# A change to a kernel

A Trainium2 kernel in raw Bass. Each change is traced through the code before it is run; then its result is given, and at the end why.

## The inputs

From the reference program:

~~~python
D_MODEL = 1024
BATCH = 1
SEQ = 512
DEPTH = 1
CHUNK = 64
N_META = 16
Q_BLOCK = 128
HEAD_DIM = 64
N_HEADS_FOX = 8
N_HEADS_SB = 8
WIDTH_FOX = N_HEADS_FOX * HEAD_DIM
WIDTH_SB = N_HEADS_SB * HEAD_DIM
D_FF = 2816
CONV_WIDTH = 3
EPS = 1e-6
SPLIT_SIZES = (WIDTH_FOX, WIDTH_FOX, WIDTH_FOX, N_HEADS_FOX,
               WIDTH_SB, WIDTH_SB, WIDTH_SB, D_MODEL, D_MODEL)
PROJ_WIDTH = sum(SPLIT_SIZES)
SPLIT_POINTS = tuple(sum(SPLIT_SIZES[:i + 1]) for i in range(len(SPLIT_SIZES) - 1))
PLE_DIM = 256
GLA_HEADS = 4
GLA_DK = 128
GLA_DV = 256
GLA_LOWRANK = 16
GLA_TAU = 16.0
GLA_CHUNK = 64
DSA_HEADS = 8
DSA_LATENT = 128
IDX_HEADS = 8
IDX_DIM = 64
TOPK_MAX = 256
REL_BUCKETS = 32
REL_MAX_DIST = 128
IN_SIZES = (
    GLA_HEADS * GLA_DK,
    GLA_HEADS * GLA_DK,
    GLA_HEADS * GLA_DV,
    GLA_HEADS * GLA_DV,
    GLA_LOWRANK,
    DSA_HEADS * DSA_LATENT,
    DSA_LATENT,
    IDX_HEADS * IDX_DIM,
    IDX_DIM,
    IDX_HEADS,
    2 * D_MODEL,
)
def setup_inputs(seed=0):
    out = dict(first_inputs(seed))
    for name, value in second_inputs(seed + 1).items():
        if name != "x":
            out[name + "_2"] = value
    return out
def setup_inputs(seed=0):
    import zlib
    import numpy as np
    out = dict(_drawn_inputs(seed))
    spreads = {}
    factors = {'conv_b': 3.174,
     'ffn1_norm_2': 4.269,
     'mix_norm_2': 2.676,
     'gla_alpha_b_2': 7.122,
     'gla_out_norm_2': 6.235,
     'ckv_norm_2': 8.0,
     'ffn2_norm_2': 5.075,
     'ple_norm_2': 8.0}
    for name, (base, spread) in spreads.items():
        noise = np.random.default_rng([zlib.crc32(name.encode()), seed]).standard_normal(out[name].shape)
        drawn = base * np.exp(spread * noise) if base else spread * noise
        out[name] = __import__('jax').numpy.asarray(drawn.astype(out[name].dtype))
    for name, factor in factors.items():
        out[name] = (out[name] * factor).astype(out[name].dtype)
    return out
~~~

## The kernel

This version passes the check below. Parts that the changes do not touch are left out, as marked.

~~~python
import math
from contextlib import ExitStack
import numpy as np
import concourse.bass as bass
from concourse import mybir
F32 = mybir.dt.float32
F32R = mybir.dt.float32r
I32 = mybir.dt.int32
ALU = mybir.AluOpType
ACT = mybir.ActivationFunctionType
AX = mybir.AxisListType
P = 128
D = 1024
KC = D // P
META = 16
SEQ = 512
T1 = SEQ + META
# ... lines 18 to 21 left out
HALF = 256
XROW = 576
BANK = 512
FF = 2816
FC = FF // P
EPS = 1e-6
NEG = -1e30
UT = 16
# ... lines 30 to 35 left out
U_WOUT = U_O + 4
U_UP = U_WOUT + 4
U_DOWN = U_UP + FC
U_END1 = U_DOWN + FC // 2
U_PLEP = U_END1
U_F1I = U_PLEP + 1
U_F1O = U_F1I + FC
U_GQK = U_F1O + FC // 2
U_GV = U_GQK + 4
# ... lines 45 to 55 left out
U_PLEG = U_F2O + FC // 2
U_END = U_PLEG + 4
(G_PRE, G_MIX, G_FFN, G_POST, G_F1, G_MIX2, G_GLA, G_F2, G_PLE, G_FIN) = range(0, 80, 8)
# ... lines 59 to 63 left out
C_N = C_BF + 1
# ... lines 65 to 90 left out
def chunk_pairs(w):
    v = w.reshape(2, P, KC, P).transpose(1, 2, 0, 3)
    return [np.ascontiguousarray(v).reshape(1, P, UT * P)]
# ... lines 94 to 100 left out
def columns(v):
    return np.asarray(v).reshape(-1, P).T
def layout(v):
    w = v["w_in"][0]
    units = std_units(w, run_of(0, 8)) + row_units(w, 1024)
    units += std_units(w, run_of(1544, 8)) + row_units(w, 2568)
# ... lines 107 to 113 stand in the diff
    units += pairs_up(v["ffn1_w_in_2"][0]) + down_units(v["ffn1_w_out_2"][0])
    w = v["mix_w_in_2"][0]
    units += std_units(w, run_of(0, 8)) + row_units(w, 1024) + row_units(w, 1536)
    blank = np.zeros((D, 24), np.float32)
    narrow = [w[:, 4112:4240], w[:, 4752:4824], blank, w[:, 3072:3088], blank[:, 0:16]]
    units += std_units(np.concatenate(narrow, axis=1), run_of(0, 2))
# ... lines 120 to 128 left out
    stream = np.concatenate(units)
# ... lines 130 to 135 left out
    cvec = np.concatenate([columns(a) for a in gains] + [columns(v["ckv_norm_2"][0]), columns(v["gla_alpha_b_2"][0])]
                          + [columns(v["conv_w"][0][t]) for t in range(3)] + [columns(v["conv_b"][0]), bf], axis=1)
    ident, masks, gmask, onehot = shape_constants()
    corners = [np.tile(m, (8, 1)) for m in (masks[0:META, P:P + META], masks[0:META, 2 * P:2 * P + META].T)]
    fw = np.concatenate([fw] + corners, axis=1)
    return {"wstream": stream, "h0": h0, "fw": fw, "cvec": cvec,
            "alpha_w": v["gla_alpha_w_2"][0], "rel_bias": v["rel_bias_2"],
            "p2": np.ascontiguousarray(v["p_2"][0, 0].T.reshape(2, P, SEQ).transpose(1, 0, 2)),
            "ident_c": ident, "masks_c": masks, "gmask_c": gmask, "onehot_c": onehot}
def build(nc, wstream, h0, fw, cvec, alpha_w, rel_bias, p2, ident_c, masks_c, gmask_c, onehot_c, out):
    n_units = wstream.shape[0]
    with ExitStack() as ctx:
        signals = {}
        def sig(name):
            if name not in signals:
                signals[name] = ctx.enter_context(nc.semaphore(name))
            return signals[name]
        place = {"at": 16512}
        def at(name, shape, dt=F32, offset=None):
            size = int(np.prod(shape[1:])) * 4
            if offset is None:
                offset = place["at"]
                place["at"] += (size + 31) // 32 * 32
            return nc.alloc_sbuf_tensor_at(name, list(shape), dt, offset=offset)
# ... lines 160 to 166 stand in the diff
        arena = place["at"]
        place["at"] += 2 * FC * SEQ * 4
        ident = at("ident", [P, P])
        masks_at = place["at"]
        masks = at("masks", [P, 3 * P + META])
        cv = at("cv", [P, C_N])
        per = at("per", [P, 48])
        small = per[:, 42:45]
        madd_tail = at("madd_tail", [P, META], F32R, offset=place["at"] - 4 * 48)
        madds_tail = at("madds_tail", [P, META], F32R, offset=place["at"] - 4 * 48 + 4 * META)
        ident_r = at("ident_r", [P, P], F32R)
        temp = place["at"]
        room = 229368 - temp
# ... lines 180 to 185 stand in the diff
        one_col = small[:, 0:1]
        neg_col = small[:, 1:2]
        eps_col = small[:, 2:3]
        half_col = per[:, 45:46]
        ps = ctx.enter_context(nc.psum_tensor("ps", [P, 8 * BANK], F32))
        regions = ps[:].rearrange("p (r c) -> p r c", c=2 * BANK)
        LO = BANK - HALF
        def chunks1(b, n=2):
            return regions[:, 2 * b:2 * b + n, LO:LO + TN]
        def bank(i, n=1):
            return ps[:, i * BANK:(i + n) * BANK]
# ... lines 197 to 213 left out
        fw0 = at("fw0", [P, KC * 8 + 2 * META], offset=temp + 4 * T1 + 64)
# ... lines 215 to 344 left out
        SBI = [None]
# ... lines 346 to 349 left out
        STAGE1 = [(0, 1), (2, 3), (4, 5), (0, 1), (2, 3), (4, 5), (6, 7), (0, 1), (2, 3)]
# ... lines 351 to 412 left out
        def stick_places(n, to):
            src = o_bank(n)
            head, i, _ = SBI[n][0]
# ... lines 416 to 422 left out
        def o_region(m, side):
            return ((0, 1), (3, 2))[m % 2][side]
        def gr_bank(c):
            return bank((3, 2, 7, 6)[c] if c < 4 else 7)
# ... lines 427 to 435 stand in the diff
            return bank(2 * (i % 2), 2)
        def glao_at(q):
            return (2, 3, 0, 2)[q]
        GR_IN_STEP = (1, 3, 3, 3, 3, 3, 2, 2, 2, 1, 1, 0, 0, 1, 1, 2, 2, 1, 1, 0, 0, 0, 1, 1, 1, 2, 2, 1, 0, 0, 0,
# ... lines 440 to 443 left out
        def gr_chunks_after(q):
            last = gr_tiles_by(q - 1) if q else UT - 1
            return [c for c in range(1, 8) if last < KC * (c + 1) <= gr_tiles_by(q)]
# ... lines 447 to 457 left out
        def norm_places(n):
            T, at_ = NORMS[n]
# ... lines 460 to 463 left out
        up0, f1, f2 = U_UP % 2, U_F1I % 2, U_F2I % 2
        NORMS = [(T1, 2), (TN, 2 * up0), (TN, 2 * (1 - up0)), (SEQ, 2 * (1 - f1)), (SEQ, 2 * (1 - f1) + 1),
# ... lines 466 to 476 left out
            return sum(6 if e in LAST_BY_PE else 7 for e in range(1, n))
        def hview(k):
            return h[:, k, META:T1]
# ... lines 480 to 489 stand in the diff
                    sp.dma_start(raw[b][:], wstream[bass.ds(i * 2 + b, 1)].rearrange("u p n -> (u p) n")
                                 ).then_inc(sig(f"raw_ready{b}"), 16)
            if n_units % 2:
                sp.wait_ge(sig("lo_done"), n_units - 2)
                sp.dma_start(raw[0][:], wstream[n_units - 1]).then_inc(sig("raw_ready0"), 16)
            for j, half in [(j + e, half) for j in (0, 2) for half in range(2) for e in range(2)]:
                cols = slice(half * BANK, (half + 1) * BANK)
                sp.wait_ge(sig("out_odd" if j % 2 else "out_even"), 2 * (j // 2) + half + 1)
                sp.dma_start(out[0, j * P:(j + 1) * P, cols], outb[j][:, cols]).then_inc(sig("stored"), 16)
            sp.wait_ge(sig("stored"), 128)
        @block.gpsimd
        def _(pool):
            def low_part(b, q, w=BANK):
# ... lines 503 to 519 stand in the diff
                    if u in HI_FIRST and q < 3:
                        pool.wait_ge(sig("hi_first"), 3 * HI_FIRST.index(u) + q + 1)
                    elif q == 0 or u in HI_FIRST:
                        pool.wait_ge(sig("hi_done"), u + 1)
                    for e in range(n):
                        ins = low_part(u % 2, q * n + e, w)
                    if q == 3:
                        ins.then_inc(sig("lo_done"), 1)
                    elif u in QUARTERED:
                        ins.then_inc(sig("lo_first"), 1)
            def low_pairs(first, last):
                with pool.Fori(first, last) as i:
                    for b in range(2):
                        pool.wait_ge(sig("hi_done"), i * 2 + (b + 1))
                        for q in range(3):
                            low_part(b, q)
                        low_part(b, 3).then_inc(sig("lo_done"), 1)
# ... lines 537 to 552 left out
        def _(act):
            step = Count(act, sig("act_step"))
            norms, roots = [1], [1]
            def weights_hi(b, pair, first=False):
# ... lines 557 to 559 left out
                nc.scalar.copy(whi[b][:], raw[b][:]).then_inc(sig("hi_done"), 1)
            def hi_of(u):
                if u < n_units:
                    weights_hi(u % 2, u // 2, u < 2)
            def hi_quarter(u, q):
                b, cols = u % 2, slice(q * BANK, (q + 1) * BANK)
# ... lines 566 to 569 left out
                if q == 3:
                    ins.then_inc(sig("hi_done"), 1)
            def hi_piece(u, q):
                b, cols = u % 2, slice(q * BANK, (q + 1) * BANK)
# ... lines 574 to 576 left out
                nc.scalar.copy(whi[b][:, cols], raw[b][:, cols]).then_inc(sig("hi_first" if q < 3 else "hi_done"), 1)
            def rsqrt_of(total, share):
# ... lines 579 to 581 left out
                nc.scalar.activation(y, total, ACT.Ln, bias=eps_col, scale=share).then_inc(sig("log_done"), 1)
                act.wait_ge(sig("log_done"), n + 1)
                nc.scalar.activation(y, y, ACT.Exp, scale=-0.5).then_inc(sig("root_done"), 1)
            def squares(view, T, wait_source, late):
# ... lines 586 to 598 left out
                total, _ = norm_places(n)
                rsqrt_of(total, 1.0 / D)
            def split_x(turn, x, T, next_weights):
                for k in range(KC):
                    act.wait_ge(sig("nt_ready"), turn * KC + k + 1)
                    nc.scalar.copy(x[:, k, 0:T], nt[k % 3][:, 0:T]).then_inc(sig("xhi_ready"), 1)
                    if k == 1:
                        hi_of(next_weights)
            def raw_x(gain, source, before, chunks=range(KC), view=hview, xh=x2hi, squared=sqa):
                for k in chunks:
                    act.wait_ge(sig(source), before(k))
                    nc.scalar.activation(xh[:, k, 0:view(k).shape[-1]], view(k), ACT.Copy,
                                         scale=cv[:, gain + k:gain + k + 1]).then_inc(sig("xhi_ready"), 1)
                    nc.scalar.activation(squared[:, k, :], view(k), ACT.Square).then_inc(sig("sq_done"), 1)
            def folded_root(n):
# ... lines 614 to 644 stand in the diff
            act.wait_ge(sig("half"), 1)
            nc.scalar.copy(qkf[:, 0, :], regions[:, STAGE1[0][0] // 2, LO:LO + T1]).then_inc(sig("q_raw"), 1)
            act.wait_ge(sig("total_done"), 1)
            nc.scalar.activation(rt[:], regions[:, 3, LO:LO + T1], ACT.Ln, bias=eps_col, scale=1.0 / D
                                 ).then_inc(sig("log_done"), 1)
            act.wait_ge(sig("log_done"), 1)
            nc.scalar.activation(rt[:], rt[:], ACT.Exp, scale=-0.5).then_inc(sig("root_done"), 1)
            hi_of(2)
# ... lines 653 to 656 left out
            hi_of(3)
            hi_of(4)
# ... lines 659 to 847 left out
            def hi_after_ple(q):
                u, cols = U_F1I + 1, slice(q * BANK, (q + 1) * BANK)
# ... lines 850 to 1156 left out
            for j in (1, 3):
                for half in range(2):
                    cols = slice(half * BANK, (half + 1) * BANK)
# ... lines 1160 to 1163 left out
        def _(dve):
            step = Count(dve, sig("dve_step"))
            norms, roots = [1], [1]
            vec = nc.vector
            def add_square(n, k):
                T, _ = NORMS[n]
# ... lines 1170 to 1174 left out
            def refined(total, share, done=None):
                n = roots[0]
                roots[0] += 1
                T = total.shape[-1]
                y, a = root[n % 2][:, 0:T], sum_place(T)
                m = root_m1[:] if T == TN else root_m[:, 0:T]
                dve.wait_ge(sig("log_done"), n + 1)
# ... lines 1182 to 1195 left out
            def norm():
                total, _ = norm_places(norms[0])
                norms[0] += 1
                return refined(total, 1.0 / D)
            def raw_low(gain, k, base, view=hview, xh=x2hi, xl=x2lo):
                T = view(k).shape[-1]
                dve.wait_ge(sig("xhi_ready"), base + k + 1)
                vec.scalar_tensor_tensor(out=xl[:, k, 0:T], in0=view(k), scalar=cv[:, gain + k:gain + k + 1],
                                         in1=xh[:, k, 0:T].bitcast(F32), op0=ALU.mult, op1=ALU.subtract
                                         ).then_inc(sig("x_ready"), 1)
# ... lines 1206 to 1221 left out
            def make_x(view, gain, T, base, xh, xl, scale, other):
                for k in range(KC + 1):
                    if k == 2:
                        other()
                    if k < KC:
                        if k >= 3:
                            dve.wait_ge(sig("x_ready"), base + k - 2)
# ... lines 1229 to 1231 left out
                    if k >= 1:
                        dve.wait_ge(sig("xhi_ready"), base + k)
                        vec.tensor_tensor(xl[:, k - 1, 0:T], nt[(k - 1) % 3][:, 0:T],
                                          xh[:, k - 1, 0:T].bitcast(F32), ALU.subtract
                                          ).then_inc(sig("x_ready"), 1)
            def add_normed(gain, T, first_token, base, mix, low):
                scale = norm()
                for k in range(KC):
                    if k >= 3:
                        dve.wait_ge(sig("res_ready"), base + k - 2)
                    step.up(vec.scalar_tensor_tensor(out=nt[k % 3][:, 0:T], in0=mix[:, k, 0:T],
                                                     scalar=cv[:, gain + k:gain + k + 1], in1=scale,
                                                     op0=ALU.mult, op1=ALU.mult))
                    if k >= 1:
                        low(k - 1)
                    step.wait()
# ... lines 1248 to 1261 stand in the diff
                dve.wait_ge(sig("sq_done"), k + 1)
# ... lines 1263 to 1268 stand in the diff
            step.up(vec.tensor_tensor(x_tail[:], h[:, :, TAIL], gains, ALU.mult))
            dve.wait_ge(sig("log_done"), 1)
            step.up(vec.tensor_scalar(one_m[:], regions[:, 3, LO:LO + T1], -0.5 / D, -0.5 * EPS, ALU.mult, ALU.add))
            dve.wait_ge(sig("root_done"), 1)
# ... lines 1273 to 1279 left out
            def wide(d):
                return regions[:, STAGE1[d][0] // 2, LO:LO + T1 - first_of(d)]
# ... lines 1282 to 1291 left out
            def fox_lo(m):
# ... lines 1293 to 1298 left out
                else:
                    head, i = FOX[m]
                    c, cols = head // 2, slice(i * P, (i + 1) * P)
# ... lines 1302 to 1310 left out
            dve.wait_ge(sig("half"), 2)
# ... lines 1312 to 1330 left out
            dve.wait_ge(sig("half"), 3)
# ... lines 1332 to 1343 left out
            dve.wait_ge(sig("half"), 4)
# ... lines 1345 to 1415 left out
            for n in range(SB_STEPS):
                for d in outs_of(FOX_STEPS + n - 1) if n else []:
                    dense_out(d)
                if n == 0:
# ... lines 1420 to 1430 left out
                    vec.tensor_tensor(corner_p[:], z, corner_l[:, T1 - 1::-1], ALU.subtract).then_inc(sig("sb_sp"), 1)
# ... lines 1432 to 1501 left out
            def scaled_mix(k, a, z, scale):
                return vec.scalar_tensor_tensor(out=nt[k % 3][:, a:z], in0=mix1[:, k, a:z],
                                                scalar=cv[:, G_MIX + k:G_MIX + k + 1], in1=scale[:, a:z],
                                                op0=ALU.mult, op1=ALU.mult)
            def to_residual(k, a, z):
                hk = h[:, k, SKIP + a:SKIP + z]
                return vec.tensor_tensor(hk, hk, nt[k % 3][:, a:z], ALU.add)
# ... lines 1509 to 1515 stand in the diff
                step.up(scaled_mix(0, a, z, mix_scale))
                step.wait()
                to_residual(0, a, z).then_inc(sig(ready), 1)
            dve.wait_ge(sig("root_done"), roots[0] + 1)
            scale = root[roots[0] % 2]
            roots[0] += 1
            for k in range(1, KC):
# ... lines 1523 to 1525 left out
                raw_low(G_FFN, k - 1, KC, whole, xhi, xlo)
                step.wait()
                to_residual(k, 0, TN).then_inc(sig("res_ready"), 1)
            raw_low(G_FFN, KC - 1, KC, whole, xhi, xlo)
            folded_sums(2)
            for q in range(2):
                dve.wait_ge(sig("unit_done"), U_UP + q + 1)
# ... lines 1533 to 1541 left out
            def take_gate(i):
                dve.wait_ge(sig("unit_done"), i * 2 + (U_UP + 1))
                vec.tensor_tensor(up[:], chunks1(U_UP % 2), two_rows, ALU.mult).then_inc(sig("up_gate"), 1)
# ... lines 1545 to 1560 left out
            def take_value(i, to):
                dve.wait_ge(sig("unit_done"), i * 2 + (U_UP + 2))
                vec.tensor_tensor(to, chunks1(1 - U_UP % 2), two_rows, ALU.mult).then_inc(sig("up_value"), 1)
            def hidden_conv(i, at=None):
# ... lines 1565 to 1588 left out
                vec.tensor_tensor(hlo[:, bass.ds(i * 2, 2), :], cvl[:], hhi[:, bass.ds(i * 2, 2), :].bitcast(F32),
                                  ALU.subtract).then_inc(sig("hid_lo"), 1)
# ... lines 1591 to 1958 left out
            for j in (0, 2):
                for half in range(2):
                    cols = slice(half * BANK, (half + 1) * BANK)
# ... lines 1962 to 1965 left out
        def _(pe):
            mm = nc.tensor.matmul
            norms = [1]
            def tile_products(slot, tile, places, xh, xl, first, last):
                cols = slice(tile * P, (tile + 1) * P)
                for p_, (w, xx) in enumerate(((whi, xh), (whi, xl), (wlo, xh))):
                    for dst, tok in places:
                        ins = mm(dst, w[slot][:, cols], xx(tok), start=first and p_ == 0, stop=last and p_ == 2,
                                 skip_group_check=True)
# ... lines 1975 to 1980 left out
            def low_ready(u, q):
                if q < 3:
                    pe.wait_ge(sig("lo_first"), 3 * QUARTERED.index(u) + q + 1)
                else:
                    pe.wait_ge(sig("lo_done"), u + 1)
# ... lines 1986 to 2000 left out
            def norm():
                n = norms[0]
                norms[0] += 1
                T, _ = NORMS[n]
# ... lines 2005 to 2010 left out
                if n in LAST_BY_PE:
                    pe.wait_ge(sig("sq_done"), 8 * n + KC)
                    for tok in parts:
                        ins = mm(total[:, tok], one_col.to_broadcast([P, P]), sq[1][:, tok], start=False, stop=True,
                                 skip_group_check=True)
                ins.then_inc(sig("total_done"), 1)
            def wide_places(banks, first_token=0):
                r, cut = regions[:, banks[0] // 2, :], first_token + HALF
                return [(r[:, LO:BANK], slice(first_token, cut)), (r[:, BANK:BANK + T1 - cut], slice(cut, T1))]
            def chunk_tile(u, c, k, banks, first_token=0):
                return tile_products(u % 2, 2 * k + c, wide_places(banks, first_token), lambda tok: xhi[:, k, tok],
                                     lambda tok: xlo[:, k, tok], k == 0, k == KC - 1)
            def v_tile(u0, j, k, banks):
                w = (u0 + k // 4) % 2
                cols, tok = slice((k % 4) * BANK, (k % 4 + 1) * BANK), v_tokens(j)
                for p_, (xx, ww) in enumerate(((xhi, whi), (xlo, whi), (xhi, wlo))):
                    ins = mm(bank(banks[0]), xx[:, k, tok], ww[w][:, cols], start=(k == 0 and p_ == 0),
                             stop=(k == KC - 1 and p_ == 2), skip_group_check=True)
                return ins
            def chunk(u, c, d):
                if freed(STAGE1[d], d):
                    pe.wait_ge(sig("evac"), freed(STAGE1[d], d))
                for k in range(KC):
                    ins = chunk_tile(u, c, k, STAGE1[d])
                ins.then_inc(sig("unit_done" if c else "half"), 1)
            def v_tail(u0, half, banks):
                for p_, ww in enumerate((whi, wlo)):
                    for g in range(4):
                        ins = mm(bank(banks[0])[group(g)], x_tail[:, 4 * half + g, :],
# ... lines 2040 to 2060 stand in the diff
            ins.then_inc(sig("total_done"), 1)
            pe.wait_ge(sig("fw_lo"), 1)
            pe.wait_ge(sig("q_raw"), 1)
            for k in range(KC):
                cols = slice(8 * k, 8 * k + 8)
                for p_, (ww, xx) in enumerate(((fwh, xhi), (fwh, xlo), (fwl, xhi))):
                    for dst, tok in wide_places(STAGE1[3]):
                        ins = mm(dst[0:8], ww[:, cols], xx[:, k, tok], start=(k == 0 and p_ == 0),
                                 stop=(k == KC - 1 and p_ == 2), skip_group_check=True)
            ins.then_inc(sig("f_done"), 1)
            chunk(1, 1, 4)
            pe.wait_ge(sig("rt_ready"), 2)
            for j in range(4):
                mm(bank(6)[:, j:j + 1], rt[0:1, v_tokens(j)], one_col[0:1], start=(j == 0), stop=False,
                   skip_group_check=True)
            mm(bank(6)[:, 4:5], one_a[0:1, 0:P], one_col[0:1], start=False, stop=True, skip_group_check=True
               ).then_inc(sig("rcol_done"), 1)
            for u in (2, 3):
                pe.wait_ge(sig("lo_done"), u + 1)
# ... lines 2080 to 2083 left out
            def v_step(u0, order, x_, d0):
                j, k = order[x_]
                d = d0 + j
                if x_ == 0:
                    pe.wait_ge(sig("lo_done"), u0 + 1)
                if (j, k) == (0, 4):
                    pe.wait_ge(sig("lo_done"), u0 + 2)
                if k == (0 if j < 4 else 3):
                    pe.wait_ge(sig("evac"), freed(STAGE1[d], d))
# ... lines 2093 to 2099 left out
            def dense(first, last):
                for t in range(first, last):
# ... lines 2102 to 2107 left out
                    if k == 0:
                        if c % 2 == 0:
                            pe.wait_ge(sig("lo_done"), u + 1)
                        pe.wait_ge(sig("evac"), freed(STAGE1[d], d))
                    ins = chunk_tile(u, c % 2, k, STAGE1[d], first_of(d))
                    if k == KC - 1:
                        ins.then_inc(sig("unit_done" if c % 2 else "half"), 1)
# ... lines 2115 to 2130 left out
            def corner_back(src):
                nc.tensor.transpose(o_bank(0)[:, 0:P], src, ident[:]).then_inc(sig("o_done"), 1)
# ... lines 2133 to 2135 left out
            for n in range(FOX_STEPS):
                if n == 0:
# ... lines 2138 to 2141 left out
                    mm(fox_scores(0, 0)[:, SEQ:T1], nident_r[:], madd_tail[:], start=False, stop=True,
                       skip_group_check=True).then_inc(sig("fox_s"), 1)
                elif n < NF:
# ... lines 2145 to 2150 left out
                    for x in range(2):
                        mm(fox_scores(n, x)[:, i * P:], nident_r[:], madd, start=False, stop=True,
                           skip_group_check=True).then_inc(sig("fox_s"), 1)
# ... lines 2154 to 2197 left out
            for n in range(SB_STEPS):
                if n < NS:
# ... lines 2200 to 2204 left out
                    if SBI[n] is None:
                        z = ps[:, 4 * BANK:4 * BANK + T1]
                        for a, e in ((0, SEQ), (SEQ, T1)):
                            for c in range(4):
                                mm(z[group(c), a:e], qz[:, c, :], qkb[:, 4 + c, a:e], start=True, stop=(e == SEQ),
                                   skip_group_check=True)
                        mm(z[:, SEQ:T1], ident_r[:], madds_tail[:], start=False, stop=True, skip_group_check=True
                           ).then_inc(sig("sb_z"), 1)
                    else:
                        for q, (head, i, _) in enumerate(SBI[n]):
                            col = 0 if q == 0 else BANK - P * (i + 1)
                            c = head // 2
                            for b in range(i + 1):
                                for x in range(2):
                                    mm(zs[x][:, col + b * P:col + (b + 1) * P],
                                       qkb[rows_of(x), 4 + c, b * P:(b + 1) * P],
                                       qkb[rows_of(x), c, i * P:(i + 1) * P], start=(q == 0 and b == 0), stop=False,
                                       skip_group_check=True)
# ... lines 2223 to 2235 left out
                elif m > 0:
                    w, subs, tw = sb_width(m), SBI[m], P
                    for x in range(2):
# ... lines 2239 to 2242 left out
                        for q, (head, i, _) in enumerate(subs):
                            col = 0 if q == 0 else BANK - P * (i + 1)
                            if has_sums(m) and i >= 2:
# ... lines 2246 to 2248 left out
                                for sp_ in parts:
                                    ins = mm(acc_[:, col + (i - 1) * P:col + i * P], neg_r.to_broadcast([P, P]),
                                             sp_[:, col + i * P:col + (i + 1) * P], start=False, stop=False,
                                             skip_group_check=True)
# ... lines 2253 to 2261 left out
                if n == SB_STEPS - 1:
                    pe.wait_ge(sig("lo_done"), U_O + 1)
                    pe.wait_ge(sig("evac"), D_END)
                    both_halves(0, 0)
                if m >= 0:
# ... lines 2267 to 2271 left out
                    else:
                        for q, (head, i, _) in enumerate(SBI[m]):
                            col = 0 if q == 0 else BANK - P * (i + 1)
                            for b in range(i + 1):
                                for x in range(2):
                                    vc = slice(64 * (head + x), 64 * (head + x) + 64)
                                    ins = mm(dst[rows_of(x), P * q:P * q + P], vb[:, b, vc],
                                             sb_a[x][:, col + b * P:col + (b + 1) * P], start=(b == 0), stop=(b == i),
                                             skip_group_check=True)
# ... lines 2281 to 2283 left out
            for m in range(8):
                if m >= 2:
                    if m % 2 == 0:
                        pe.wait_ge(sig("lo_done"), U_O + m // 2 + 1)
# ... lines 2288 to 2290 left out
            for j in range(4):
                u = U_WOUT + j
                pe.wait_ge(sig("lo_done"), u + 1)
# ... lines 2294 to 2309 left out
            for src, first in ((sq_sum1, True), (sq[1], False)):
                if not first:
                    pe.wait_ge(sig("sq_done"), 2 * KC)
                for j, t in enumerate(MIX_BLOCKS):
                    ins = mm(mix_sums[:, j:j + 1], src[:, t:t + P], one_col, start=first and j == 0,
                             stop=not first and j == 4, skip_group_check=True)
            ins.then_inc(sig("total_done"), 1)
            norms[0] += 1
            pe.wait_ge(sig("mix_ready"), 5)
            pe.wait_ge(sig("norm_root"), 1)
            for j in range(5):
# ... lines 2321 to 2326 stand in the diff
                pe.wait_ge(sig("lo_done"), i * 2 + (U_UP + q + 1))
                if waits:
                    pe.wait_ge(sig("up_value" if q else "up_gate"), i - 1)
                unit(b, TN, xhi, xlo)
            def raw_pair(unit0, x_base, order, T, xh, xl, to):
                b, seen = unit0 % 2, set()
                for q, k in order:
                    if unit0 + q in QUARTERED:
                        if k % 2 == 0:
                            low_ready(unit0 + q, k // 2)
                    elif ("unit", q) not in seen:
                        pe.wait_ge(sig("lo_done"), unit0 + q + 1)
                    if k not in seen:
                        pe.wait_ge(sig("x_ready"), x_base + k + 1)
# ... lines 2341 to 2346 left out
            def down(unit0, layer):
# ... lines 2348 to 2368 left out
                pe.wait_ge(sig("lo_done"), unit0 + 1)
                two(b0, 0, True, False).then_inc(sig("unit_done"), 1)
                with pe.Fori(0, (FC // 2 - 2) // 2) as i:
                    for b in range(2):
                        pe.wait_ge(sig("lo_done"), i * 2 + (unit0 + 2 + b))
                        two((b0 + 1 + b) % 2, i * 2 + (1 + b), False, False).then_inc(sig("unit_done"), 1)
                rest = FC // 2 - 1 - 2 * ((FC // 2 - 2) // 2)
                for q in range(rest):
# ... lines 2377 to 2379 left out
                    pe.wait_ge(sig("lo_done"), unit0 + j + 1)
# ... lines 2381 to 2385 left out
            def first_high(q, half):
                for c in range(2):
                    dst, tok = places_of(q, c, TN)[half]
                    mm(dst, whi[(U_UP + q) % 2][:, c * P:(c + 1) * P], xhi[:, 0, tok], start=True, stop=False,
                       skip_group_check=True)
            def first_low(q):
                for c in range(2):
                    for w, xx in ((whi, xlo), (wlo, xhi)):
                        for dst, tok in places_of(q, c, TN):
                            mm(dst, w[(U_UP + q) % 2][:, c * P:(c + 1) * P], xx[:, 0, tok], start=False, stop=False,
                               skip_group_check=True)
            pe.wait_ge(sig("lo_done"), U_UP + 1)
            pe.wait_ge(sig("norm_root"), 3)
            first_high(0, 0)
            pe.wait_ge(sig("xhi_ready"), KC + 1)
            first_high(0, 1)
            pe.wait_ge(sig("hi_first"), 3 * HI_FIRST.index(U_UP + 1) + 1)
# ... lines 2403 to 2497 left out
            for u in range(U_GV, U_SPC):
                half, first = (u - U_GV) // 2, (u - U_GV) % 2 == 0
# ... lines 2500 to 2503 left out
                for j in range(4):
                    for k in range(4):
                        tok, cols = slice(j * P, (j + 1) * P), slice(k * BANK, (k + 1) * BANK)
                        for p_, (xx, ww) in enumerate(((x2hi, whi), (x2lo, whi), (x2hi, wlo))):
                            ins = mm(gv_bank(half, j), xx[:, k if first else k + 4, tok], ww[u % 2][:, cols],
                                     start=(first and k == 0 and p_ == 0), stop=(not first and k == 3 and p_ == 2),
                                     skip_group_check=True)
# ... lines 2511 to 2785 left out
    masks = np.concatenate([
        -1.0 * (r >= c), NEG * (c > r), NEG * (r >= c),
        np.where((late >= 0) & (late < q), 0.0, NEG)], axis=1)
# ... lines 2789 to 2797 left out
    return np.eye(P, dtype=np.float32), masks.astype(np.float32), packed, onehot
# ... lines 2799 to 2817 left out
~~~

## The check

Each version is built for the chip and then run in the instruction-level simulator with its race detector on. The run must end, and the outputs must be finite and agree with the reference within bounds. A version can fail by a data race, a semaphore race, a deadlock, NaN or inf, wrong values, a read of memory that it has not written, or a refusal by the build. The simulator fills memory that was never written with NaN and refuses most reads of bytes that still belong to an earlier tile.

## Change 1, to the kernel above

~~~diff
--- before.py
+++ after.py
@@ -107,7 +107,8 @@
     units += std_units(w, run_of(3080, 16))
     fw = w[:, 1536:1544].reshape(KC, P, 8).transpose(1, 0, 2).reshape(P, KC * 8)
     tokens = np.concatenate([v["meta_tokens"], v["x"][0]])
-    h0 = np.ascontiguousarray(tokens.T.reshape(KC, P, T1).transpose(1, 0, 2))
+    h0 = tokens.T.reshape(KC, P, T1).transpose(1, 0, 2).reshape(P, KC * T1)
+    h0 = np.concatenate([columns(v["norm_gains"][0][0]), h0], axis=1)
     units += std_units(np.concatenate([v["w_o_fox"][0], v["w_o_sb"][0]]), run_of(0, 8))
     units += std_units(v["w_out"][0], run_of(0, 8))
     units += pairs_up(v["w_up"][0]) + down_units(v["w_down"][0]) + chunk_pairs(v["ple_w_proj_2"][0])
@@ -160,7 +161,9 @@
         raw = [at(f"raw{b}", [P, UT * P]) for b in range(2)]
         whi = [at(f"whi{b}", [P, UT * P], F32R) for b in range(2)]
         wlo = [at(f"wlo{b}", [P, UT * P], F32R) for b in range(2)]
-        h = at("h", [P, KC, T1])
+        h_at = place["at"]
+        hg = at("hg", [P, KC + KC * T1])
+        h = at("h", [P, KC, T1], offset=h_at + 4 * KC)
         x_at = place["at"]
         xhi, xlo = (at(name, [P, KC, XROW], F32R)[:, :, 0:T1] for name in ("xhi", "xlo"))
         x_spare = x_at + 8 * KC * SEQ
@@ -180,6 +183,7 @@
         masks_r = at("masks_r", [P, 2 * P + META], F32R, offset=masks_at + 4 * P)
         madd = masks_r[:, 0:P]
         madds = masks_r[:, P:2 * P]
+        idle = at("idle", [P, HALF], offset=arena)
         ntri_r = at("ntri_r", [P, P], F32R, offset=temp + 14720)
         neg_r = at("neg_r", [P, 8], F32R, offset=temp + 14720 + 4 * P)[:, 0:1]
         assert 14720 + 4 * P + 32 <= room
@@ -427,9 +431,9 @@
         def gv_bank(half, j):
             return bank(4 * (1 - half) + j)
         PIECE = {u: P for u in (U_UP, U_UP + 1, U_PLEP, U_F1I, U_F1I + 1, U_GR + 2, U_GR + 3, U_MG1, U_DSAO + 1)}
-        QUARTERED = [0, U_UP + 1, U_UP + 2, U_PLEP, U_F1I, U_F1I + 1, U_F1I + 2, U_PLEG + 3]
+        QUARTERED = [0, 1, U_UP + 1, U_UP + 2, U_PLEP, U_F1I, U_F1I + 1, U_F1I + 2, U_PLEG + 3]
         PIECE[U_F1I + 2] = PIECE[U_UP + 2] = BANK
-        HI_FIRST = [0, U_UP + 1, U_UP + 2, U_F1I + 1]
+        HI_FIRST = [0, 1, U_UP + 1, U_UP + 2, U_F1I + 1]
         PIECE[U_PLEG + 3] = P
         PIECE.update({u: 2 * P for u in (U_GQK + 2, U_MG1 + 3, U_GLAO, U_PLEG + 2)})
         def mg1_banks(i):
@@ -480,10 +484,13 @@
         block = ctx.enter_context(nc.Block())
         @block.sync
         def _(sp):
-            sp.dma_start(cv[:], cvec).then_inc(sig("gains_in"), 16)
-            for q in range(4):
-                sp.dma_start(h[:, 2 * q:2 * q + 2, :], h0[:, 2 * q:2 * q + 2, :]).then_inc(sig(f"h_in{q}"), 16)
+            sp.dma_start(hg[:, 0:KC + T1], h0[:, 0:KC + T1]).then_inc(sig("h_in"), 16)
+            sp.dma_start(hg[:, KC + T1:KC + 3 * T1], h0[:, KC + T1:KC + 3 * T1]).then_inc(sig("part_in2"), 16)
+            sp.dma_start(hg[:, KC + 3 * T1:], h0[:, KC + 3 * T1:]).then_inc(sig("part_in3"), 16)
             sp.dma_start(raw[1][:], wstream[1]).then_inc(sig("raw_ready1"), 16)
+            sp.dma_start(fw0[:], fw).then_inc(sig("consts_in"), 16)
+            sp.dma_start(ident[:], ident_c).then_inc(sig("consts_in"), 16)
+            sp.dma_start(masks[:], masks_c).then_inc(sig("consts_in"), 16)
             with sp.Fori(1, n_units // 2) as i:
                 for b in range(2):
                     sp.wait_ge(sig("lo_done"), i * 2 + (b - 1))
@@ -503,17 +510,14 @@
                 cols = slice(q * w, (q + 1) * w)
                 return nc.gpsimd.tensor_tensor(wlo[b][:, cols], raw[b][:, cols], whi[b][:, cols].bitcast(F32),
                                                ALU.subtract)
+            pool.wait_ge(sig("lo_done"), 1)
             for q in range(4):
                 if q < 3:
-                    pool.wait_ge(sig("hi_first"), q + 1)
-                    low_part(0, q).then_inc(sig("lo_first"), 1)
-                else:
-                    pool.wait_ge(sig("hi_done"), 1)
-                    low_part(0, q).then_inc(sig("lo_done"), 1)
-            pool.wait_ge(sig("hi_done"), 2)
-            for q in range(3):
-                low_part(1, q)
-            low_part(1, 3).then_inc(sig("lo_done"), 1)
+                    pool.wait_ge(sig("hi_first"), 3 + q + 1)
+                    low_part(1, q).then_inc(sig("lo_first"), 1)
+                else:
+                    pool.wait_ge(sig("hi_done"), 2)
+                    low_part(1, q).then_inc(sig("lo_done"), 1)
             def low_parts(u, w):
                 n = BANK // w
                 for q in range(4):
@@ -614,31 +618,31 @@
                 norms[0] += 1
                 act.wait_ge(sig("total_done"), n + 1)
                 rsqrt_of(norm_places(n)[0], 1.0 / D)
+            act.dma_start(raw[0][:, 0:BANK], wstream[0][:, 0:BANK]).then_inc(sig("part_in0"), 16)
+            act.dma_start(raw[0][:, BANK:], wstream[0][:, BANK:]).then_inc(sig("part_in1"), 16)
+            act.dma_start(cv[:], cvec).then_inc(sig("gains_in"), 16)
+            nc.scalar.preload_act_table_set("natural_log_exp_and_others")
             for q in range(4):
-                act.dma_start(raw[0][:, q * BANK:(q + 1) * BANK], wstream[0][:, q * BANK:(q + 1) * BANK]
-                              ).then_inc(sig(f"part_in{q}"), 16)
-            act.dma_start(fw0[:], fw).then_inc(sig("fw_in"), 16)
-            act.dma_start(ident[:], ident_c).then_inc(sig("ident_in"), 16)
-            act.dma_start(masks[:], masks_c).then_inc(sig("masks_in"), 16)
-            act.wait_ge(sig("gains_in"), 16)
-            for q in range(4):
-                act.wait_ge(sig(f"part_in{q}"), 16)
+                if q < 2:
+                    act.wait_ge(sig(f"part_in{q}"), 16)
                 cols = slice(q * BANK, (q + 1) * BANK)
                 nc.scalar.copy(whi[0][:, cols], raw[0][:, cols]).then_inc(sig("hi_first" if q < 3 else "hi_done"), 1)
-                act.wait_ge(sig(f"h_in{q}"), 16)
                 for k in (2 * q, 2 * q + 1):
-                    nc.scalar.activation(xhi[:, k, :], h[:, k, :], ACT.Copy, scale=cv[:, G_PRE + k:G_PRE + k + 1]
+                    if k in (0, 1, 3):
+                        act.wait_ge(sig({0: "h_in", 1: "part_in2", 3: "part_in3"}[k]), 16)
+                    nc.scalar.activation(xhi[:, k, :], h[:, k, :], ACT.Copy, scale=hg[:, k:k + 1]
                                          ).then_inc(sig("xhi_ready"), 1)
-            hi_of(1)
-            nc.scalar.preload_act_table_set("natural_log_exp_and_others")
+            act.wait_ge(sig("raw_ready1"), 16)
+            for q in range(4):
+                cols = slice(q * BANK, (q + 1) * BANK)
+                nc.scalar.copy(whi[1][:, cols], raw[1][:, cols]).then_inc(sig("hi_first" if q < 3 else "hi_done"), 1)
             for k in range(KC):
                 nc.scalar.activation(sq0[:, k, :], h[:, k, :], ACT.Square).then_inc(sig("sq_done"), 1)
-            act.wait_ge(sig("fw_in"), 16)
+            act.wait_ge(sig("consts_in"), 48)
+            act.wait_ge(sig("gains_in"), 16)
             nc.scalar.copy(fwh[:], fw0[:, 0:KC * 8]).then_inc(sig("fw_hi"), 1)
             nc.scalar.copy(madd_tail[:], fw0[:, KC * 8:KC * 8 + META]).then_inc(sig("exact_r"), 1)
             nc.scalar.copy(madds_tail[:], fw0[:, KC * 8 + META:]).then_inc(sig("exact_r"), 1)
-            act.wait_ge(sig("ident_in"), 16)
-            act.wait_ge(sig("masks_in"), 16)
             nc.scalar.copy(ident_r[:], ident[:]).then_inc(sig("exact_r"), 1)
             nc.scalar.activation(nident_r[:], ident[:], ACT.Copy, scale=-1.0).then_inc(sig("exact_r"), 1)
             nc.scalar.copy(masks_r[:], masks[:, P:]).then_inc(sig("exact_r"), 1)
@@ -1248,14 +1252,19 @@
                     hk = h[:, k, first_token:first_token + T]
                     vec.tensor_tensor(hk, hk, nt[k % 3][:, 0:T], ALU.add).then_inc(sig("res_ready"), 1)
                 low(KC - 1)
+            vec.memset(idle[:], 0.0).then_inc(sig("cols_ready"), 1)
             step.up(vec.memset(small[:, 0:1], 1.0))
             step.up(vec.memset(small[:, 1:2], -1.0))
             step.up(vec.memset(half_col, -0.5))
             vec.memset(small[:, 2:3], EPS).then_inc(sig("cols_ready"), 1)
-            dve.wait_ge(sig("gains_in"), 16)
             for k in range(KC):
+                if k % 2 == 0:
+                    q, cols = k // 2, slice(k * HALF, k * HALF + BANK)
+                    dve.wait_ge(sig("hi_first" if q < 3 else "hi_done"), q + 1 if q < 3 else 1)
+                    vec.tensor_tensor(wlo[0][:, cols], raw[0][:, cols], whi[0][:, cols].bitcast(F32), ALU.subtract
+                                      ).then_inc(sig("lo_first" if q < 3 else "lo_done"), 1)
                 dve.wait_ge(sig("xhi_ready"), k + 1)
-                vec.scalar_tensor_tensor(out=xlo[:, k, :], in0=h[:, k, :], scalar=cv[:, G_PRE + k:G_PRE + k + 1],
+                vec.scalar_tensor_tensor(out=xlo[:, k, :], in0=h[:, k, :], scalar=hg[:, k:k + 1],
                                          in1=xhi[:, k, :].bitcast(F32), op0=ALU.mult, op1=ALU.subtract
                                          ).then_inc(sig("x_ready"), 1)
             for k in range(1, KC):
@@ -1263,6 +1272,7 @@
                 if k >= 2:
                     dve.wait_ge(sig("sq_first"), k - 1)
                 vec.tensor_tensor(sq0[:, 0, :], sq0[:, 0, :], sq0[:, k, :], ALU.add).then_inc(sig("sq_first"), 1)
+            dve.wait_ge(sig("gains_in"), 16)
             dve.wait_ge(sig("fw_hi"), 1)
             vec.tensor_tensor(fwl[:], fw0[:, 0:KC * 8], fwh[:].bitcast(F32), ALU.subtract).then_inc(sig("fw_lo"), 1)
             gains = cv[:, G_PRE:G_PRE + KC].rearrange("p (k a) -> p k a", a=1).to_broadcast([P, KC, 32])
@@ -1509,7 +1519,7 @@
             dve.wait_ge(sig("total_done"), 2)
             vec.tensor_scalar(mix_mean, mix_sums, 1.0 / D, EPS, ALU.mult, ALU.add).then_inc(sig("norm_mean"), 1)
             norms[0] += 1
-            dve.wait_ge(sig("log_done"), roots[0] + 1)
+            dve.wait_ge(sig("norm_half"), 1)
             for a, z, ready in ((0, HALF, "norm_mean"), (HALF, TN, "res_ready")):
                 if a:
                     dve.wait_ge(sig("norm_root"), 2)
@@ -2040,21 +2050,45 @@
                                  ww[(u0 + half) % 2][:, g * BANK:(g + 1) * BANK].bitcast(F32),
                                  start=(half == 0 and p_ == 0), stop=(half == 1 and p_ == 1), skip_group_check=True)
                 return ins
+            def idle_turns(n):
+                for _ in range(n):
+                    mm(bank(7)[:, 0:HALF], idle[:, 0:P], idle[:], start=True, stop=True)
+            def high_tile(k, c):
+                for dst, tok in wide_places(STAGE1[c]):
+                    ins = mm(dst, whi[0][:, (2 * k + c) * P:(2 * k + c + 1) * P], xhi[:, k, tok], start=k == 0,
+                             stop=False, skip_group_check=True)
+                return ins
+            def low_tile(k, c):
+                cols = slice((2 * k + c) * P, (2 * k + c + 1) * P)
+                for w, xx, last in ((whi, xlo, False), (wlo, xhi, k == KC - 1)):
+                    for dst, tok in wide_places(STAGE1[c]):
+                        ins = mm(dst, w[0][:, cols], xx[:, k, tok], start=False, stop=last, skip_group_check=True)
+                return ins
+            pe.wait_ge(sig("cols_ready"), 1)
+            idle_turns(10)
+            pe.wait_ge(sig("hi_first"), 1)
+            idle_turns(1)
+            for k in range(KC + 1):
+                if k < KC:
+                    if k % 2 == 0:
+                        pe.wait_ge(sig("hi_first" if k < 6 else "hi_done"), k // 2 + 1 if k < 6 else 1)
+                    pe.wait_ge(sig("xhi_ready"), k + 1)
+                    for c in range(2):
+                        high_tile(k, c)
+                if k >= 1:
+                    if k % 2 == 1:
+                        low_ready(0, k // 2)
+                    pe.wait_ge(sig("x_ready"), k)
+                    for c in range(2):
+                        ins = low_tile(k - 1, c)
+                        if k == KC:
+                            ins.then_inc(sig("unit_done" if c else "half"), 1)
             for k in range(KC):
                 if k % 2 == 0:
-                    if k < 6:
-                        pe.wait_ge(sig("lo_first"), k // 2 + 1)
-                    else:
-                        pe.wait_ge(sig("lo_done"), 1)
-                pe.wait_ge(sig("x_ready"), k + 1)
-                ins = chunk_tile(0, 0, k, STAGE1[0])
-                if k == KC - 1:
-                    ins.then_inc(sig("half"), 1)
-                ins = chunk_tile(0, 1, k, STAGE1[1])
-            ins.then_inc(sig("unit_done"), 1)
-            pe.wait_ge(sig("lo_done"), 2)
-            chunk(1, 0, 2)
-            pe.wait_ge(sig("cols_ready"), 1)
+                    low_ready(1, k // 2)
+                ins = chunk_tile(1, 0, k, STAGE1[2])
+            ins.then_inc(sig("half"), 1)
+            pe.wait_ge(sig("cols_ready"), 2)
             pe.wait_ge(sig("sq_first"), 7)
             for dst, tok in wide_places((6, 7)):
                 ins = mm(dst, one_col.to_broadcast([P, P]), sq0[:, 0, tok], start=True, stop=True)
@@ -2321,6 +2355,8 @@
                 n = P if j < 4 else TN - 4 * P
                 ins = mm(mix_scale[:, j * P:j * P + n], mix_root[:, j:j + 1].to_broadcast([P, P]), ident[:, P - n:],
                          start=True, stop=True, skip_group_check=True)
+                if j == 1:
+                    ins.then_inc(sig("norm_half"), 1)
             ins.then_inc(sig("log_done"), 1)
             def up_unit(i, q, waits):
                 b = q
~~~

### Trace

1. The diff, hunk by hunk.
   - `layout`: `h0` becomes `[P, 8 + 8*528]`, with the pre-norm gains in front.
   - Allocation: new `hg`, with `h` aliased 32 bytes inside it; new `idle`, `[P, 256]`, at `arena`.
   - `QUARTERED` and `HI_FIRST` gain unit 1.
   - SP: `h` comes in three DMAs (`h_in`, `part_in2`, `part_in3`), and three constant DMAs share `consts_in`.
   - Pool: its unit 0 work goes, and unit 1 is quartered.
   - ACT: two DMAs bring `raw[0]` and one brings `cv`; the table preload is earlier; the `whi[1]` copy is quartered.
   - DVE: new `idle` memset, the low part of unit 0, scalars from `hg`, a later `gains_in` wait, and `norm_half` in place of `log_done`.
   - PE: idle matmuls in bank 7, unit 0 split into high and low tiles, quartered unit 1, `cols_ready` at 2, and a `norm_half` increment.

2. Layout of `hg`. It holds 4232 floats, or 16928 bytes, which is 529*32. `h` starts 32 bytes in and ends at 32+16896 = 16928, inside `hg`. DMA 1 covers columns 0:536, the gains and k=0. DMA 2 covers 536:1592, k=1,2. DMA 3 covers the rest, k=3..7. ACT waits at k=0, 1 and 3, so every `h[:, k]` has landed before its read. DVE reads after `xhi_ready` k+1, which follows ACT's waits. The scalar `hg[:, k:k+1]` is a legal [P,1] fp32 operand. The gains equal `G_PRE` if `gains` lists that norm first; that line is left out.

3. Space. The bytes are 16512 + 6*8192 = 65664; `hg` gives 82592; `xhi` and `xlo` at 18432 each give 119456, the arena. Adding 90112 gives 209568; `ident` 210080; `masks` 211680. With `cv` at 262 columns (1048 bytes, padded to 1056) it reaches 212736; `per` 212928; `ident_r` 213440 = `temp`. Room is then 15928, and the printed assert needs 14720+512+32 = 15264. The growth is 32 bytes. Other `temp` users are left out, and the printed check holds.

4. `raw[0]` and the unit 0 high part. `part_in0` guards columns 0:512 and `part_in1` guards 512:2048; ACT waits on them at q=0 and q=1. `hi_first` goes to 3, then `hi_done` to 1. DVE at k=0,2,4,6 takes columns 0:512, 512:1024, 1024:1536 and 1536:2048, after `hi_first` 1,2,3 and `hi_done` 1. The quarters match.

5. Can two engines' increments of `lo_first` or `lo_done` meet one wait? DVE raises `lo_first` to 3 and then `lo_done` to 1. Pool first runs `pool.wait_ge(sig("lo_done"), 1)`, and only then raises `lo_first` to 4..6 and `lo_done` to 2. DVE touches neither again in the printed lines. The increments are ordered by that wait.

6. Unit 1. ACT waits for `raw_ready1` 16, then raises `hi_first` to 4,5,6 and `hi_done` to 2. Pool waits for 3+q+1 = 4,5,6, then `hi_done` 2. PE's `low_ready(1, q)` waits for 3*1+q+1 = 4,5,6, then `lo_done` 2. Later units use `.index`, as in `3 * HI_FIRST.index(U_UP + 1) + 1` = 7, so they shift by the same three increments.

7. Refill of `raw[0]`. At i=1, b=0 SP waits for `lo_done` 1, raised by DVE's last quarter. That follows DVE's earlier quarters and, through `hi_done`, ACT's copies. Pool writes `wlo[0]` for unit 2 after having waited for `lo_done` 1, so it is ordered behind DVE's writes.

8. PE's unit 0 loop.
   - k=0: waits for `hi_first` 1 and `xhi_ready` 1; high tiles start banks 0,1 and 2,3, each bank once.
   - k=1: `xhi_ready` 2, high tiles; then `low_ready(0, 0)`, `x_ready` 1, low tile 0.
   - k=4: `hi_first` 3, high tile 4; low tile 3 lies in quarter 1, waited for at k=3.
   - k=7: `low_ready(0, 3)` is `lo_done` 1, then low tile 6.
   - k=8: `x_ready` 8, low tile 7 with stop on the last product; c=0 raises `half`, c=1 raises `unit_done`.
   Each start comes before every accumulating product of its bank, and no second start clears bits. Unit 1's c=0 chunk goes to banks 4,5, first used there, and raises `half` to 2.

9. Could the idle matmuls read unwritten or shared bytes? `vec.memset(idle[:], 0.0)` raises `cols_ready` to 1 and PE waits for 1. All eleven matmuls precede `half` 1, and ACT writes `qkf` only after `half` 1. `sq0` is another early writer, and ACT writes it with no wait on PE. Its place is left out. However, `qkf[:, 0]` is written at `half` 1 while `sq0[:, 0]` is still to be read for the total, so those two cannot overlap; whether `qkf` starts at `arena` is not printed. Nothing printed puts `sq0` on `idle`.

10. Bank 7. The idle writes and the later total are both PE writes, which complete in program order per the Trainium skill's TensorE page. The total starts afresh, and ACT reads after `total_done`. The operands are fp32 with 256 output columns, inside one bank.

11. `cols_ready`. The second increment sits on the eps memset, after the other columns on the same strict-FIFO engine; PE waits for 2 before using `one_col`. ACT's `eps_col` read follows `total_done`, behind that wait. Other `cols_ready` waits, if any, are left out.

12. Constants. `consts_in` reaches 48 only when all three DMAs are complete, so sharing it is sound. ACT waits for 48 before `fw0`, `ident` and `masks`; DVE's `fw0` read follows `fw_hi`. `cv` is first read after `gains_in` on ACT and DVE both. Copy works with any table set (the Trainium skill's ScalarE page), so the earlier preload is harmless.

13. `norm_half`. PE raises it after j=1, columns 0:256 of `mix_scale`, and goes on writing j=2.. while DVE reads 0:HALF. Is that one bank? The two-bank views start at `LO` = 256, so 256 columns end a bank and column 256 begins the next. If `mix_scale` has that layout, DVE and PE touch different banks; its definition is left out. The second half waits for `norm_root` 2, whose increment is also left out; the HALF split fits the bank edge. No printed line shows a clash.

14. Forecast: all counts agree, and the new ordering chains close. The riskiest new access is DVE's early read of `mix_scale`, closed by the `norm_half` increment at j=1 together with the split at `HALF`; next is `idle` at `arena`, released by `half`. The version is expected to pass.

Verdict before the run: it passes the check (chance of passing: 82 in 100).

### Result

The version read memory that it had not written, or went out of bounds.

~~~text
RuntimeError: Attempt to read data for sbuf tensor h_56 (id: 13) accessed memory that's potentially conflicting with
  - hg_55 (line 160, 
~~~

## Trying a fix

The message names a read of `h_56` whose bytes may conflict with `hg_55`; after "(line 160, " it is cut. The change loads the residual by three DMAs into `hg`, then reads it through the second tensor that `h = at("h", [P, KC, T1], offset=h_at + 4 * KC)` places on the same bytes. `hg` spans 4 * (8 + 8 * 528) = 16928 bytes; `h` covers its last 16896. After `h_in` reaches 16, ACT's first `xhi` activation reads `h[:, k, :]`, never written through `h`, so the bytes still belong to `hg`. Step 2 checks addresses and arrival, not ownership. Loads and reads need one tensor. Making `h` a view of `hg` mends every printed use of `h` and keeps the joined DMA. The other printed overlaps show no read through a tensor that lacks its own write.

~~~diff
--- before.py
+++ after.py
@@ -162,7 +162,6 @@
         whi = [at(f"whi{b}", [P, UT * P], F32R) for b in range(2)]
         wlo = [at(f"wlo{b}", [P, UT * P], F32R) for b in range(2)]
-        h_at = place["at"]
         hg = at("hg", [P, KC + KC * T1])
-        h = at("h", [P, KC, T1], offset=h_at + 4 * KC)
+        h = hg[:, KC:KC + KC * T1].rearrange("p (k t) -> p k t", t=T1)
         x_at = place["at"]
         xhi, xlo = (at(name, [P, KC, XROW], F32R)[:, :, 0:T1] for name in ("xhi", "xlo"))
~~~

The view starts 8 floats into `hg` and steps 528 floats per chunk, so every address, wait and space total stays the same, while DMAs, gains and residual now use one tensor. Slicing a rearranged view is already done with `regions`. Left-out lines might use `h` in a way that only a tensor allows. A second fault could lie in `idle` at `arena`, if `sq0` shares those bytes, or in `mix_scale`. These weigh moderately against a pass. Chance of passing: 80 in 100.

The patched version passed the check.

The pass confirms that one tensor for loads and reads removes the refusal, and that no second fault in `idle` or `mix_scale` stops the check. Addresses, transfers and waits are unchanged, so the patch quiets the check over a program that does the same as before. It adds no order and gives up no part of the change; no hunk was tested alone, and the patched version was not run on a chip.

## Why change 1 failed

The rule comes from the message and from the check's own statement: the simulator refuses most reads through one allocated tensor of bytes last written through another, whatever the addresses and semaphores say. Before the change, SP's DMAs wrote `h[:, 2 * q:2 * q + 2, :]` and the engines read `h`, so writer and reader shared one tensor.

On a chip the old form reads the same bytes after semaphores that count the full 16, which the Trainium skill's DMA page takes as all data landed. Only the checker objects.

The trace in hindsight. Step 2 left out the deciding question. It worked out that `h` "starts 32 bytes in and ends at 32+16896 = 16928, inside `hg`", and concluded that "every `h[:, k]` has landed before its read". Those sums and the arrival of the data hold, but the step took for granted that bytes written as `hg` may be read as `h`, and never asked under which name they were written. The forecast in step 14 that the version would pass rests on that gap and was false.

The printed code showed it: `at` returns `nc.alloc_sbuf_tensor_at(name, ...)`, so each call makes its own tensor, while the patched version makes one call and takes `h` as a view. The check states the refusal.

The access that step 14 named as the riskiest, DVE's early read of `mix_scale`, was not the failure.

To carry over. When a raw allocation at an explicit offset lays a second named tensor over bytes that a DMA or an engine writes under another name, check which name wrote each byte before the first read; matching addresses and semaphores do not satisfy this simulator, while a view of the same tensor does.
